# A change to a kernel

A Trainium2 kernel in raw Bass. Each change is traced through the code before it is run; then its result is given, and at the end why.

## The inputs

From the reference program:

~~~python
D_MODEL = 1024
BATCH = 1
SEQ = 1024
DEPTH = 1
D_MIX = D_MODEL
CONV_WIDTH = D_MIX // 2
CONV_K = 3
ATTN_HEADS = 8
HEAD_DIM = 64
ATTN_WIDTH = ATTN_HEADS * HEAD_DIM
IDX_HEADS = 8
IDX_DIM = 64
TOPK_MAX = 256
Q_BLOCK = 128
GROUP_DIM = 64
N_GROUPS = D_MIX // GROUP_DIM
NORM_EPS = 1e-6
NEG_INF = -1e30
IN_SPLIT_SIZES = (CONV_WIDTH, CONV_WIDTH, CONV_WIDTH, CONV_WIDTH,
                  ATTN_WIDTH, ATTN_WIDTH, ATTN_WIDTH, ATTN_WIDTH,
                  IDX_HEADS * IDX_DIM, IDX_DIM, IDX_HEADS)
IN_COLS = sum(IN_SPLIT_SIZES)
kernel_name = "hybrid_shortconv_dsa_alibi_adaln"
_drawn_inputs = setup_inputs
def setup_inputs(seed: int = 0) -> dict:
    key = jax.random.key(seed)
    ks = jax.random.split(key, 12)
    f32 = jnp.float32
    x = jax.random.normal(ks[0], (BATCH, SEQ, D_MODEL), f32)
    c = jax.random.normal(ks[1], (BATCH, D_MODEL), f32)
    w_ada = jax.random.normal(ks[2], (DEPTH, D_MODEL, 3 * D_MODEL), f32) * (0.5 * D_MODEL ** -0.5)
    b_ada = jax.random.normal(ks[3], (DEPTH, 3 * D_MODEL), f32) * 0.02
    w_in = jax.random.normal(ks[4], (DEPTH, D_MODEL, IN_COLS), f32) * (D_MODEL ** -0.5)
    conv_w = jax.random.normal(ks[5], (DEPTH, CONV_K, CONV_WIDTH), f32) * (CONV_K ** -0.5)
    conv_b = jax.random.normal(ks[6], (DEPTH, CONV_WIDTH), f32) * 0.02
    idx_k_gain = 1.0 + 0.02 * jax.random.normal(ks[7], (DEPTH, IDX_DIM), f32)
    idx_k_bias = 0.02 * jax.random.normal(ks[8], (DEPTH, IDX_DIM), f32)
    mix_norm_gain = 1.0 + 0.02 * jax.random.normal(ks[9], (DEPTH, D_MIX), f32)
    w_out = jax.random.normal(ks[10], (DEPTH, D_MIX, D_MODEL), f32) * (D_MIX ** -0.5)
    final_gain = 1.0 + 0.02 * jax.random.normal(ks[11], (D_MODEL,), f32)
    return {"x": x, "c": c, "w_ada": w_ada, "b_ada": b_ada, "w_in": w_in,
            "conv_w": conv_w, "conv_b": conv_b, "idx_k_gain": idx_k_gain,
            "idx_k_bias": idx_k_bias, "mix_norm_gain": mix_norm_gain,
            "w_out": w_out, "final_gain": final_gain}
def setup_inputs(seed=0):
    import zlib
    import numpy as np
    out = dict(_drawn_inputs(seed))
    spreads = {}
    factors = {'conv_b': 8.0,
     'idx_k_gain': 4.777,
     'idx_k_bias': 5.523,
     'mix_norm_gain': 8.0,
     'final_gain': 2.824}
    for name, (base, spread) in spreads.items():
        noise = np.random.default_rng([zlib.crc32(name.encode()), seed]).standard_normal(out[name].shape)
        drawn = base * np.exp(spread * noise) if base else spread * noise
        out[name] = __import__('jax').numpy.asarray(drawn.astype(out[name].dtype))
    for name, factor in factors.items():
        out[name] = (out[name] * factor).astype(out[name].dtype)
    return out
~~~

## The kernel

This version passes the check below. Parts that the changes do not touch are left out, as marked.

~~~python
from contextlib import ExitStack
import concourse.bass as bass
from concourse import mybir
P = 128
S = 1024
DM = 1024
KT = DM // P
NT = S // P
HALF = 512
HD = 64
HEADS = 8
PAIRS = HEADS // 2
CONVW = 512
CT = CONVW // P
TOPK = min(256, S // 4)
SEL0 = TOPK // P
NSEL = NT - SEL0
EPS = 1e-6
NEG = -1e30
DVE_ROWS = 6
SLOPE = [2.0 ** (-8.0 * (i + 1) / HEADS) for i in range(HEADS)]
ATT_SCALE = HD ** -0.5
IDX_SCALE = (HD ** -0.5) * (HEADS ** -0.5)
COL_CB, COL_CC, COL_CX, COL_CZ = 0, 512, 1024, 1536
COL_Q, COL_K, COL_V, COL_AZ = 2048, 2560, 3072, 3584
COL_QI, COL_KI = 4096, 4608
KIW = HD + HEADS
# ... lines 28 to 30 left out
ALU = mybir.AluOpType
ACT = mybir.ActivationFunctionType
N_KI = 0
N_QI = 1
N_CONV = N_QI + HEADS * HD // P
N_ATT = N_CONV + 4 * CT
N_OUT = N_ATT + 4 * PAIRS
N_TILES = N_OUT + KT
BLOCKS = [7, 6, 0, 1, 2, 3, 4, 5]
EARLY = KT - 1
def out_tile(i):
    return (0, 2 * i) if i < 4 else (4, min(BLOCKS[2 * (i - 4):2 * (i - 4) + 2]))
A_CONV = 2 * N_CONV
A_ATT = A_CONV + 8 * CT
# ... lines 45 to 57 left out
ATT_UNIT = attention_units()
def att_tile(kind, pr):
    return N_ATT + 4 * pr + ("qkzv" if pr == 0 else "qzkv").index(kind)
A_OUT = A_ATT + len(ATT_UNIT)
O_VEC, O_MOD, O_GATE = 0, 1, 2
O_CONV = 4
O_ATT = O_CONV + 2 * CT
VW = 2 * HD + 2
V_C, V_BADA, V_CW, V_CB, V_GAIN, V_KG, V_KB, V_ROWS = 0, 8, 32, 44, 48, 56, 57, 58
FILL = [[], *[[j] for j in range(7)], [7, 8], *[[j] for j in range(9, 16)]]
OUT_STEP, LAST_OUT_STEP = 5, 4
PART_STEP = {2 + j: (j // 2, j % 2) for j in range(2 * EARLY)}
SCORE_FILL = {2 + 6 * j: j for j in range(8)}
SIGN_GOAL = S + 1 - 2 * TOPK
MIX_STEP = {0: [0, 1], 1: [2, 3], 4: [4], 5: [5], 6: [6]}
MIX_DVE = [1, 3]
TAKE = {s: ("qzkv"[j // 4], j // 2 % 2) for s in range(16) for j in FILL[s] if j % 2 == 1}
def score_col(t):
    return P * sum(j + 1 for j in range(SEL0, t))
def build(nc, x, c, w_ada, b_ada, w_in, conv_w, conv_b, idx_k_gain, idx_k_bias, mix_gain, w_out, final_gain, out):
    with ExitStack() as ctx:
        def sb(name, shape, dt, stack=ctx):
            return stack.enter_context(nc.sbuf_tensor(name, shape, dt))
        def ps(name, shape):
            return ctx.enter_context(nc.psum_tensor(name, shape, F32))
        def sem(name):
            return ctx.enter_context(nc.semaphore(name))
        def region(spec):
            with ExitStack() as st:
                return [sb(name, shape, dt, st) for name, shape, dt in spec]
        (ada_mod,) = region([("ada_mod", [P, 4, KT, HALF], F32)])
        h_hi = sb("h_hi", [P, KT, S], F32R)
        h_lo = sb("h_lo", [P, KT, S], F32R)
        w_raw = [sb(f"w_raw{i}", [P, KT, P], F32) for i in range(2)]
        w_hi = [sb(f"w_hi{i}", [P, KT, P], F32R) for i in range(2)]
        w_lo = [sb(f"w_lo{i}", [P, KT, P], F32R) for i in range(2)]
# ... lines 94 to 99 left out
        silu_c = sb("silu_c", [P, 3, KT], F32)
        mod = sb("mod", [P, 3 * KT], F32)
# ... lines 102 to 104 left out
        stat = sb("stat", [P, 3, NT], F32)
# ... lines 106 to 129 left out
        (res,) = region([("res", [P, NT, S], F32)])
        sb("region_a", [P, 12 * S + 8], F32)
        h_tmp, k_tmp, ki_hi, ki_lo, rel, dist = region(
            [("h_tmp", [P, 4, HALF], F32), ("k_tmp", [P, S], F32),
             ("ki_hi", [P, S], F32R), ("ki_lo", [P, S], F32R), ("rel", [P, 2, S], F32),
             ("dist", [P, S], F32)])
# ... lines 136 to 144 left out
        out_t, _, fgain, square = region(
            [("out_t", [P, 2, S], F32), ("behind_o_norm", [P, NT * 2 * (VW + HD + 1) - S], F32), ("fgain", [P, DM], F32),
             ("square", [P, 2, S], F32)])
# ... lines 148 to 150 left out
        ps_a = ps("ps_a", [P, 2, HALF])
        ps_l = ps("ps_l", [P, 2, S])
        ps_o = ps("ps_o", [P, 2, HALF])
        rows_in = sem("rows_in")
        x_loaded = [sem("x_loaded0"), sem("x_loaded1")]
        ada_in = [sem(f"ada_in{i}") for i in range(6)]
# ... lines 157 to 160 left out
        w_ready = sem("w_ready")
# ... lines 162 to 166 left out
        silu_done = sem("silu_done")
        ada_summed = sem("ada_summed")
# ... lines 169 to 172 left out
        x_inverse = sem("x_inverse")
        x_scaled = sem("x_scaled")
        x_turned = sem("x_turned")
        h_made = sem("h_made")
        h_high = sem("h_high")
        h_low = [sem("h_low_even"), sem("h_low_odd")]
        ki_done = sem("ki_done")
# ... lines 180 to 207 left out
        first_low = sem("first_low")
        k_twice = sem("k_twice")
# ... lines 210 to 233 left out
        fg_in = sem("fg_in")
        out_turned = sem("out_turned")
        out_added = sem("out_added")
        f_square = sem("f_square")
        f_sum = sem("f_sum")
        f_mean = sem("f_mean")
        f_root = sem("f_root")
        f_inverse = sem("f_inverse")
        f_scaled = sem("f_scaled")
        f_done = sem("f_done")
        f_done_pool = sem("f_done_pool")
        stored = sem("stored")
        block = ctx.enter_context(nc.Block())
        def wait_taken(eng, a):
            eng.wait_ge(taken[a % 2], a // 2 + 1)
        def wait_o_taken(eng, o):
            eng.wait_ge(o_taken[o % 2], o // 2 + 1)
        def wait_mixed(eng, kt):
            if kt in MIX_DVE:
                eng.wait_ge(y_low_dve, MIX_DVE.index(kt) + 1)
            else:
                eng.wait_ge(y_low, kt + 1 - sum(k < kt for k in MIX_DVE))
        def res_block(i):
            return res[:, :, BLOCKS[i] * P:(BLOCKS[i] + 1) * P]
        def own_rows(hh):
            return slice(hh * HD, (hh + 1) * HD)
        def wait_unit_taken(eng, kind, pr):
            for half in range(2):
                wait_taken(eng, ATT_UNIT[kind, pr, half])
        def v_part(half, first):
            return v_cat[:, 4 * half:4 * half + 4, :, first:first + HD]
        def y_rows(kt):
            return y[:, bass.ds(kt, 1), :].rearrange("p a s -> p (a s)")
        def score_of(t):
            return score[:, score_col(t):score_col(t + 1)]
        @block.sync
        def _(sp):
# ... lines 271 to 284 left out
            def load_ada(j):
                dst = ada_mod[:, j, :, :] if j < 4 else ada_gate[:, j - 4, :, :]
                sp.dma_start(dst, wa[:, :, j * HALF:(j + 1) * HALF]).then_inc(ada_in[j], 16)
            def load_w(slot, src, free=None):
                if free is not None:
                    sp.wait_ge(w_ready, free)
                sp.dma_start(w_raw[slot][:, :, 0:src.shape[2]], src).then_inc(w_in_sem[slot], 16)
            for j in range(4):
                load_ada(j)
# ... lines 294 to 299 left out
                load_w(n % 2, wi[:, :, COL_QI + i * P:COL_QI + (i + 1) * P], n - 1)
            def double_keys(pr):
                if pr == 0:
                    sp.wait_ge(first_low, 4)
                else:
                    wait_unit_taken(sp, "k", pr)
                for part in (k_hi[pr % 2], k_lo[pr % 2]):
                    sp.dma_start(part[HD:P, 0, :].bitcast(F32), part[0:HD, 0, :].bitcast(F32)).then_inc(k_twice, 16)
                    sp.dma_start(part[0:HD, 1, :].bitcast(F32), part[HD:P, 1, :].bitcast(F32)).then_inc(k_twice, 16)
            for g in range(CT):
                for j, col in enumerate((COL_CC, COL_CX, COL_CB, COL_CZ)):
# ... lines 311 to 320 left out
            for i in range(8):
# ... lines 322 to 328 left out
                if i == 4:
                    sp.wait_ge(logits_done, 6 * NT)
                    sp.dma_start(res[:, 0:6, :], xt[:, 0:6, :]).then_inc(res_in, 16)
                if i == 6:
                    sp.wait_ge(logits_done, HEADS * NT)
                    sp.dma_start(res[:, 6:NT, :], xt[:, 6:NT, :]).then_inc(res_in, 16)
                    sp.wait_ge(p_turned, HEADS * NT)
                    sp.dma_start(fgain[:], final_gain.rearrange("(a n) -> a n", a=1).to_broadcast([P, DM])).then_inc(fg_in, 16)
            ot = out.rearrange("a (t p) d -> p (a t) d", p=P)
            for t in range(NT):
                if t < DVE_ROWS:
                    sp.wait_ge(f_done, t + 1)
                else:
                    sp.wait_ge(f_done_pool, t - DVE_ROWS + 1)
                sp.dma_start(ot[:, t, :], res[:, t, :]).then_inc(stored, 16)
            sp.wait_ge(stored, 16 * NT)
        def w_low(pool, slot, high, width=P):
            pool.wait_ge(w_high, high)
            nc.gpsimd.tensor_tensor(w_lo[slot][:, :, 0:width], w_raw[slot][:, :, 0:width],
                                    w_hi[slot][:, :, 0:width].bitcast(F32), ALU.subtract).then_inc(w_ready, 1)
        def w_low_n(pool, n):
            w_low(pool, n % 2, n + 1, KIW if n == N_KI else P)
        @block.gpsimd
        def _(pool):
            steps = [0]
            def link(ins):
                steps[0] += 1
                ins.then_inc(const_step, 1)
                pool.wait_ge(const_step, steps[0])
# ... lines 358 to 384 left out
            for g in range(CT):
                def split_ahead(j):
                    w_low(pool, (N_CONV + 2 + j) % 2, g * 4 + (N_CONV + 3 + j))
                def taken_by_act(unit):
                    pool.wait_ge(taken[0], g * 4 + (A_CONV + unit) // 2 + 1)
                    pool.wait_ge(taken[1], g * 4 + (A_CONV + unit) // 2 + 1)
# ... lines 391 to 409 left out
                pool.wait_ge(conv_yz, g * 2 + 1)
                nc.gpsimd.tensor_tensor(y_rows(g), y_rows(g), c_e[:], ALU.mult).then_inc(conv_yz, 1)
                pool.wait_ge(conv_yz, g * 2 + 2)
                pool.wait_ge(o_taken[0], g + (O_CONV // 2 + 1))
                pool.wait_ge(o_taken[1], g + (O_CONV // 2 + 1))
                nc.gpsimd.tensor_tensor(y_rows(g), y_rows(g), c_sd[:], ALU.mult).then_inc(conv_done, 1)
            pool.wait_ge(bisect, 1)
            nc.gpsimd.memset(v_cat[:, :, :, HD:HD + 1].bitcast(F32), 1.0).then_inc(v_ones, 1)
            nc.gpsimd.memset(v_cat[:, :, :, VW - 1:VW].bitcast(F32), 0.0).then_inc(v_ones, 1)
            pool.wait_ge(v_ones, 2)
            def first_low_op(i, dst, raw, high):
                nc.gpsimd.tensor_tensor(dst, raw, high.bitcast(F32), ALU.subtract).then_inc(first_low, 1)
                pool.wait_ge(first_low, i + 1)
            for half in range(2):
                cols = slice(half * HALF, (half + 1) * HALF)
                wait_taken(pool, ATT_UNIT["q", 0, half])
                for hh in range(2):
                    own, other = own_rows(hh), own_rows(1 - hh)
                    first_low_op(2 * half + hh, q_s[0][other, hh, cols], a_raw[own, half, :], q_s[0][own, hh, cols])
            w_low_n(pool, N_ATT + 2)
            for half in range(2):
                cols = slice(half * HALF, (half + 1) * HALF)
                wait_taken(pool, ATT_UNIT["k", 0, half])
                for hh in range(2):
                    own = own_rows(hh)
                    first_low_op(4 + 2 * half + hh, k_lo[0][own, hh, cols], a_raw[own, half, :], k_hi[0][own, hh, cols])
            w_low_n(pool, N_ATT + 3)
            for half in range(2):
                cols = slice(half * HALF, (half + 1) * HALF)
                pool.wait_ge(z_tanh, 2 * half + 2)
                nc.gpsimd.tensor_tensor(y[:, CT, cols], y[:, CT, cols], a_raw[:, half, :], ALU.mult).then_inc(z_gate, 1)
            w_low_n(pool, N_ATT + 4)
            w_low_n(pool, N_ATT + 5)
# ... lines 443 to 452 left out
                                            ALU.subtract).then_inc(y_low, 1)
                if kt >= 3:
                    w_low_n(pool, N_OUT + kt - 1)
            for n in range(N_OUT + 6, N_TILES):
                w_low_n(pool, n)
            pool.wait_ge(fg_in, 16)
            for i in range(NT - DVE_ROWS):
                t = DVE_ROWS + i
                pool.wait_ge(f_scaled, i + 1)
                nc.gpsimd.tensor_tensor(res[:, t, :], res[:, t, :], fgain[:], ALU.mult).then_inc(f_done_pool, 1)
        @block.scalar
        def _(act):
            wait_o_taken(act, O_VEC)
            nc.scalar.activation(silu_c[:, 0, :], vec[:, V_C:V_C + KT], ACT.Tanh, scale=0.5).then_inc(silu_tanh, 1)
            for t in range(NT):
                if t % 4 == 0:
# ... lines 469 to 471 left out
                nc.scalar.activation(rel[:, t % 2, :], x_in[:, t, :], ACT.Square,
                                     accum_out=stat[:, 0, t:t + 1]).then_inc(x_square, 1)
            act.wait_ge(x_mean, 1)
            nc.scalar.activation(stat[:, 1, :], stat[:, 0, :], ACT.Sqrt).then_inc(x_root, 1)
            def w_high_part(slot, loads, width=P):
                act.wait_ge(w_in_sem[slot], loads)
                nc.scalar.activation(w_hi[slot][:, :, 0:width], w_raw[slot][:, :, 0:width], ACT.Copy).then_inc(w_high, 1)
            def w_high_n(n):
                if n < N_TILES:
                    w_high_part(n % 2, 16 * (n // 2 + 1), KIW if n == N_KI else P)
            act.wait_ge(x_inverse, 1)
            for t in range(NT):
                nc.scalar.activation(x_in[:, t, :], x_in[:, t, :], ACT.Copy, scale=stat[:, 2, t:t + 1]).then_inc(x_scaled, 1)
            w_high_n(N_KI)
            w_high_n(N_QI)
            for i in range(2 * KT):
                kt, half = i % KT, i // KT
                act.wait_ge(h_made, i + 1)
                nc.scalar.activation(h_hi[:, kt, half * HALF:(half + 1) * HALF], h_tmp[:, i % 4, :],
                                     ACT.Copy).then_inc(h_high, 1)
            def take_qi(n):
                for half in range(2):
                    act.wait_ge(proj_done, 2 * n + half + 1)
                    for hh in range(2):
                        own = own_rows(hh)
                        nc.scalar.activation(qi_s[own, 2 * (n - N_QI) + hh, half * HALF:(half + 1) * HALF],
                                             ps_a[own, half, :], ACT.Copy).then_inc(qi_high, 1)
                w_high_n(n + 2)
            act.wait_ge(proj_done, 2)
# ... lines 501 to 505 left out
            act.wait_ge(ki_made, 1)
            nc.scalar.activation(ki_hi[:], k_tmp[:], ACT.Copy).then_inc(ki_high, 1)
            take_qi(N_QI + 2)
            take_qi(N_QI + 3)
            def take_conv(unit, dst, scale=1.0):
                nc.scalar.activation(dst[:, (unit % 2) * HALF:(unit % 2 + 1) * HALF], ps_a[:, unit % 2, :], ACT.Copy,
                                     scale=scale).then_inc(taken[unit % 2], 1)
            for i in range(NSEL * HEADS):
                nk = P * (SEL0 + i // HEADS + 1)
                act.wait_ge(scored, i + 1)
                if i >= 2:
                    act.wait_ge(rel_added, i - 1)
                nc.scalar.activation(rel[:, i % 2, 0:nk], ps_l[:, i % 2, 0:nk], ACT.Relu).then_inc(relu_done, 1)
                if i in SCORE_FILL and SCORE_FILL[i] % 2 == 1:
                    unit = SCORE_FILL[i] // 2
                    act.wait_ge(proj_done, A_CONV + unit + 1)
                    take_conv(unit, c_a if unit < 2 else c_b)
                    if unit % 2 == 1:
                        w_high_n(N_CONV + 2 + unit // 2)
            def column(first, g):
                return vec[:, bass.ds(g + first, 1)]
            def conv_w_high(g, j):
                n = N_CONV + j
                w_high_part(n % 2, g * 32 + 16 * (n // 2 + 1))
            def count_last(slot):
                act.wait_ge(cand_ready, slot + 1)
                nc.scalar.activation(sign_out[:], score_of(NT - 1), ACT.Sign, scale=-1.0,
                                     bias=cand[:, NSEL - 1:NSEL].bitcast(F32),
                                     accum_out=cnt[:, NSEL - 1:NSEL]).then_inc(act_counted, 1)
            SLOT = {4: 0, 5: 1, 6: 2, 7: 3, 8: 5, 9: 6, 10: 7, 11: 8}
            def conv_products(g):
# ... lines 537 to 563 left out
            def conv_norm(g):
                for h in range(2):
                    act.wait_ge(conv_stat, g * 2 + (h + 1))
                    nc.scalar.activation(c_sd[:, h * HALF:(h + 1) * HALF], ps_o[:, h, :], ACT.Ln,
                                         bias=eps[:, 0:1]).then_inc(conv_ln, 1)
                for h in range(2):
                    act.wait_ge(conv_ln, g * 2 + (h + 1))
                    nc.scalar.activation(c_sd[:, h * HALF:(h + 1) * HALF], c_sd[:, h * HALF:(h + 1) * HALF], ACT.Exp,
                                         scale=-0.5).then_inc(o_taken[h], 1)
# ... lines 573 to 642 left out
            def turn_high(u):
                nk = P * (u % NT + 1)
                act.wait_ge(p_turned, u + 1)
                nc.scalar.activation(pt_hi[:, 0:nk], ps_l[:, u % 2, 0:nk], ACT.Copy).then_inc(pt_high, 1)
            def softmax_exp(u):
                nk = P * (u % NT + 1)
                act.wait_ge(masked, u + 1)
                nc.scalar.activation(logit[:, u % 2, 0:nk], logit[:, u % 2, 0:nk], ACT.Exp, scale=-1.0,
                                     bias=neg_max[:, u:u + 1]).then_inc(exp_done, 1)
            def copy_low(g):
                act.wait_ge(pv_done, 2 * g + 2)
                if g >= 2:
                    wait_o_taken(act, O_ATT + g - 2)
                nc.scalar.activation(o_low[:, g % 2, :, :],
                                     ps_o[:, g % 2, :].rearrange("p (t n) -> p t n", t=2)[:, :, HD + 1:VW],
                                     ACT.Copy).then_inc(low_copied, 1)
            def square_out(pr):
                wait_o_taken(act, O_ATT + NT * (pr + 1) - 1)
                wait_o_taken(act, O_ATT + NT * (pr + 1) - 2)
                nc.scalar.activation(o_norm.rearrange("p (t e v) -> p t e v", e=2, v=HD), o_raw[:, :, :, 0:HD],
                                     ACT.Square).then_inc(o_square, 1)
            def root_out(pr):
                act.wait_ge(o_var, pr + 1)
                nc.scalar.activation(o_stat[:, 2, :, :], o_stat[:, 1, :, :], ACT.Sqrt,
                                     scale=1.0 / HD).then_inc(o_root, 1)
            def take_part(m, half):
                act.wait_ge(proj_done, ATT_UNIT["part", m, half] + 1)
                wait_mixed(act, m)
                nc.scalar.activation(y[:, m, half * HALF:(half + 1) * HALF], ps_a[:, half, :], ACT.Copy,
                                     scale=mod[:, 2 * KT + m:2 * KT + m + 1]).then_inc(taken[half], 1)
                if half == 1 and m % 2 == 1:
                    w_high_n(N_OUT + m // 2 + 2)
            def mix_high(kt):
                if kt < CT:
                    act.wait_ge(conv_done, kt + 1)
                else:
                    wait_unit_taken(act, "out", kt - CT)
                nc.scalar.activation(h_hi[:, kt, :], y[:, kt, :], ACT.Copy).then_inc(y_high, 1)
# ... lines 681 to 711 left out
            def square_block(m):
                act.wait_ge(out_added, m + 1)
                if m >= 2:
                    act.wait_ge(f_sum, m - 1)
                nc.scalar.activation(square[:, m % 2, :].rearrange("p (t n) -> p t n", n=P),
                                     res_block(m), ACT.Square).then_inc(f_square, 1)
            for h in range(2):
                act.wait_ge(proj_done, A_OUT + h + 1)
                nc.scalar.activation(out_t[:, 0, h * HALF:(h + 1) * HALF], ps_a[:, h, :], ACT.Copy,
                                     scale=mod[:, 2 * KT + BLOCKS[0]:2 * KT + BLOCKS[0] + 1]).then_inc(taken[h], 1)
            for i in range(1, KT):
                if i in (1, 3):
# ... lines 724 to 727 left out
            act.wait_ge(f_mean, 1)
            nc.scalar.activation(stat[:, 1, :], stat[:, 0, :], ACT.Sqrt).then_inc(f_root, 1)
            act.wait_ge(f_inverse, 1)
            for t in range(DVE_ROWS, NT):
                nc.scalar.activation(res[:, t, :], res[:, t, :], ACT.Copy, scale=stat[:, 2, t:t + 1]).then_inc(f_scaled, 1)
        @block.vector
        def _(dve):
            steps = [0]
            def link(ins):
                steps[0] += 1
                ins.then_inc(dve_step, 1)
                dve.wait_ge(dve_step, steps[0])
            V = nc.vector
            dve.wait_ge(pe_small, 1)
            link(V.tensor_copy(vec[:], ps_o[:, 0, 0:V_ROWS]))
            V.tensor_scalar(half_gain[:], vec[:, V_GAIN:V_GAIN + 8], 0.5, None, ALU.mult).then_inc(o_taken[0], 1)
            dve.wait_ge(silu_tanh, 1)
            link(V.scalar_tensor_tensor(silu_c[:, 1, :], silu_c[:, 0, :], 1.0, vec[:, V_C:V_C + KT], ALU.add, ALU.mult))
            V.tensor_scalar(silu_c[:, 0, :], silu_c[:, 1, :], 0.5, None, ALU.mult).then_inc(silu_done, 1)
            def sum_ada(j, weights, partial):
                dve.wait_ge(ada_in[j], 16)
                link(V.tensor_scalar(partial, weights[:, 0, :], silu_c[:, 0, 0:1], None, ALU.mult))
                for kt in range(1, KT):
                    ins = V.scalar_tensor_tensor(partial, weights[:, kt, :], silu_c[:, 0, kt:kt + 1], partial,
                                                 ALU.mult, ALU.add)
                    if kt < KT - 1:
                        link(ins)
                ins.then_inc(ada_summed, 1)
            dve.wait_ge(silu_done, 1)
            sum_ada(0, ada_mod[:, 0, :, :], h_tmp[:, 0, :])
            dve.wait_ge(x_square, NT)
            V.tensor_scalar(stat[:, 0, :], stat[:, 0, :], 1.0 / DM, EPS, ALU.mult, ALU.add).then_inc(x_mean, 1)
            dve.wait_ge(x_root, 1)
            V.reciprocal(stat[:, 2, :], stat[:, 1, :]).then_inc(x_inverse, 1)
            for j in range(1, 4):
                sum_ada(j, ada_mod[:, j, :, :], h_tmp[:, j, :])
            dve.wait_ge(pe_small, 2)
            link(V.tensor_tensor(mod[:, 0:2 * KT], ps_o[:, 1, 0:2 * KT], vec[:, V_BADA:V_BADA + 2 * KT], ALU.add))
            V.tensor_scalar(mod[:, KT:2 * KT], mod[:, KT:2 * KT], 1.0, None, ALU.add).then_inc(o_taken[1], 1)
            wait_o_taken(dve, O_MOD)
            def h_low_odd(i):
                kt, cols = i % KT, slice((i // KT) * HALF, (i // KT + 1) * HALF)
                dve.wait_ge(h_high, i + 1)
                V.tensor_tensor(h_lo[:, kt, cols], h_tmp[:, i % 4, :], h_hi[:, kt, cols].bitcast(F32),
                                ALU.subtract).then_inc(h_low[1], 1)
            for i in range(2 * KT):
                kt = i % KT
                dve.wait_ge(x_turned, i + 1)
                if i >= 4:
                    dve.wait_ge(h_low[i % 2], i // 2 - 1)
                V.tensor_scalar(h_tmp[:, i % 4, :], ps_l[:, i // 2 % 2, (i % 2) * HALF:(i % 2 + 1) * HALF],
                                mod[:, KT + kt:KT + kt + 1], mod[:, kt:kt + 1], ALU.mult, ALU.add).then_inc(h_made, 1)
                if i >= 2 and i % 2 == 0:
                    h_low_odd(i - 1)
            h_low_odd(2 * KT - 1)
            for half in range(2):
                dve.wait_ge(proj_done, half + 1)
                V.tensor_copy(k_tmp[0:KIW, half * HALF:(half + 1) * HALF], ps_a[0:KIW, half, :]).then_inc(taken[half], 1)
            def qi_low(n):
                for half in range(2):
                    cols = slice(half * HALF, (half + 1) * HALF)
                    dve.wait_ge(qi_high, 4 * (n - N_QI) + 2 * half + 2)
                    for hh in range(2):
                        own, head = own_rows(hh), 2 * (n - N_QI) + hh
                        last = V.tensor_tensor(qi_s[own_rows(1 - hh), head, cols], ps_a[own, half, :],
                                               qi_s[own, head, cols].bitcast(F32), ALU.subtract)
                    last.then_inc(taken[half], 1)
# ... lines 795 to 844 left out
            MINE, LAST = NSEL - 1, slice(NSEL - 1, NSEL)
            def reach(j):
                nk = P * (SEL0 + j + 1)
                V.tensor_scalar(rel[:, j % 2, 0:nk], score_of(SEL0 + j), cand[:, j:j + 1].bitcast(F32),
                                0.0, ALU.is_ge, ALU.add, accum_out=cnt[:, j:j + 1]).then_inc(bisect, 1)
# ... lines 850 to 858 left out
            ROUND = MINE + 5
# ... lines 860 to 908 left out
            def gate_out(pr, cols, src):
                return V.scalar_tensor_tensor(y[:, CT + pr, cols], src, half_gain[:, CT + pr:CT + pr + 1],
                                              y[:, CT + pr, cols], ALU.mult, ALU.mult)
# ... lines 912 to 943 left out
            def mask(u):
                t, head = u % NT, u // NT
                nk = P * (t + 1)
                bias = near[:, 2 * P - nk:2 * P] if t < SEL0 else score_of(t)
                dve.wait_ge(logits_done, u + 1)
                if u >= 2:
                    dve.wait_ge(p_turned, u - 1)
                V.tensor_tensor_reduce(logit[:, u % 2, 0:nk], ps_l[:, u % 2, 0:nk], bias, -SLOPE[head], 3e38,
                                       ALU.add, ALU.min, neg_max[:, u:u + 1]).then_inc(masked, 1)
            def turn_low(u):
                nk = P * (u % NT + 1)
                dve.wait_ge(pt_high, u + 1)
                V.tensor_tensor(pt_lo[:, 0:nk], ps_l[:, u % 2, 0:nk], pt_hi[:, 0:nk].bitcast(F32),
                                ALU.subtract).then_inc(pt_low, 1)
            def sum_out(g):
                t0, hh = 2 * g % NT, 2 * g // NT % 2
                dve.wait_ge(low_copied, g + 1)
                if g % NT == 0 and g > 0:
                    dve.wait_ge(o_scaled, g // NT)
                V.tensor_tensor(o_raw[:, t0:t0 + 2, hh, :],
                                ps_o[:, g % 2, :].rearrange("p (t n) -> p t n", t=2)[:, :, 0:HD + 1],
                                o_low[:, g % 2, :, :], ALU.add).then_inc(o_taken[g % 2], 1)
            def variance_out(pr):
                weights = o_raw[:, :, :, HD]
                dve.wait_ge(o_square, pr + 1)
                link(V.tensor_reduce(o_stat[:, 0, :, :], o_norm.rearrange("p (t e v) -> p t e v", e=2, v=HD),
                                     axis=mybir.AxisListType.X, op=ALU.add))
                link(V.scalar_tensor_tensor(o_stat[:, 1, :, :], weights, HD * EPS, weights, ALU.mult, ALU.mult))
                V.tensor_tensor(o_stat[:, 1, :, :], o_stat[:, 1, :, :], o_stat[:, 0, :, :],
                                ALU.add).then_inc(o_var, 1)
            def scale_out(pr):
                dve.wait_ge(o_root, pr + 1)
                link(V.reciprocal(o_stat[:, 3, :, :], o_stat[:, 2, :, :]))
                V.tensor_tensor(o_norm.rearrange("p (t e v) -> p t e v", e=2, v=HD), o_raw[:, :, :, 0:HD],
                                o_stat[:, 3, :, :].unsqueeze(3).to_broadcast([P, NT, 2, HD]),
                                ALU.mult).then_inc(o_scaled, 1)
# ... lines 980 to 1023 left out
            def sum_block(m):
                dve.wait_ge(f_square, m + 1)
                V.tensor_reduce(f_part[:, :, m], square[:, m % 2, :].rearrange("p (t n) -> p t n", n=P),
                                axis=mybir.AxisListType.X, op=ALU.add).then_inc(f_sum, 1)
            def add_block(i):
                dve.wait_ge(out_turned, i + 1)
                V.tensor_tensor(res_block(i), ps_l[:, i % 2, :].rearrange("p (t n) -> p t n", n=P), res_block(i),
                                ALU.add).then_inc(out_added, 1)
            for i in range(1, KT):
                m = BLOCKS[i]
                for h in range(2):
# ... lines 1035 to 1039 left out
                    V.scalar_tensor_tensor(out_t[:, i % 2, cols], ps_a[:, h, :], mod[:, 2 * KT + m:2 * KT + m + 1],
                                           y[:, m, cols], ALU.mult, ALU.add).then_inc(taken[h], 1)
                add_block(i - 1)
                if i >= 2:
# ... lines 1044 to 1048 left out
            link(V.tensor_reduce(stat[:, 0, :], f_part[:], axis=mybir.AxisListType.X, op=ALU.add))
            V.tensor_scalar(stat[:, 0, :], stat[:, 0, :], 1.0 / DM, EPS, ALU.mult, ALU.add).then_inc(f_mean, 1)
            dve.wait_ge(f_root, 1)
            V.reciprocal(stat[:, 2, :], stat[:, 1, :]).then_inc(f_inverse, 1)
            dve.wait_ge(f_inverse, 1)
            dve.wait_ge(fg_in, 16)
            for t in range(DVE_ROWS):
                V.scalar_tensor_tensor(res[:, t, :], res[:, t, :], stat[:, 2, t:t + 1], fgain[:],
                                       ALU.mult, ALU.mult).then_inc(f_done, 1)
        @block.tensor
        def _(pe):
            T = nc.tensor
            pe.wait_ge(const_step, 3)
            pe.wait_ge(rows_in, 9 * 16)
            T.transpose(ps_o[:, 0, 0:V_ROWS], rows[:, :], ident[0:V_ROWS, 0:V_ROWS]).then_inc(pe_small, 1)
            def modulate(j, partial, bank, col):
                pe.wait_ge(ada_summed, j + 1)
                for m in range(HALF // P):
                    last = T.matmul(ps_o[:, bank, col + m:col + m + 1], partial[:, m * P:(m + 1) * P], ones[:],
                                    start=True, stop=True)
                return last
            def turn_x(i):
                kt, half = i % KT, i // KT
                if kt == 0:
                    pe.wait_ge(x_scaled, 4 * half + 4)
                if i >= 4:
                    pe.wait_ge(h_made, i - 3)
                for t in range(4):
                    c0 = (i % 2) * HALF + t * P
                    last = T.transpose(ps_l[:, i // 2 % 2, c0:c0 + P], x_in[:, 4 * half + t, kt * P:(kt + 1) * P],
                                       ident[:])
                last.then_inc(x_turned, 1)
            for j in range(3):
                modulate(j, h_tmp[:, j, :], 1, 4 * j)
            for i in range(4):
                turn_x(i)
            modulate(3, h_tmp[:, 3, :], 1, 12).then_inc(pe_small, 1)
            for i in range(4, 12):
                turn_x(i)
            def project_part(slot, bank, k0, k1, width=P):
                cols = slice(bank * HALF, (bank + 1) * HALF)
                dst = ps_a[0:width, bank, :]
                for kt in range(k0, k1):
                    T.matmul(dst, w_hi[slot][:, kt, 0:width], h_hi[:, kt, cols], start=(kt == 0), stop=False)
                    T.matmul(dst, w_hi[slot][:, kt, 0:width], h_lo[:, kt, cols], start=False, stop=False)
                    last = T.matmul(dst, w_lo[slot][:, kt, 0:width], h_hi[:, kt, cols], start=False, stop=(kt == KT - 1))
                return last
            pe.wait_ge(w_ready, 1)
            for half in range(2):
                for parity in range(2):
                    pe.wait_ge(h_low[parity], 4 * half + 4)
                project_part(0, half, 0, KT, KIW).then_inc(proj_done, 1)
                if half == 0:
                    for i in range(12, 16):
                        turn_x(i)
            def project(n, a):
                pe.wait_ge(w_ready, n + 1)
                for h in range(2):
                    if a >= 2:
                        wait_taken(pe, a + h - 2)
                    project_part(n % 2, h, 0, KT).then_inc(proj_done, 1)
            project(N_QI, 2 * N_QI)
            for h in range(2):
                wait_taken(pe, h)
            pe.wait_ge(h_made, 2 * KT)
            for t in range(NT):
                last = T.transpose(ps_l[:, 0, t * P:t * P + KIW], k_tmp[0:KIW, t * P:(t + 1) * P], ident[0:KIW, 0:KIW])
            last.then_inc(ki_done, 1)
# ... lines 1117 to 1129 left out
            for i in range(NSEL * HEADS):
# ... lines 1131 to 1138 left out
                    T.matmul(dst, qi_s[:, h, tok], ki_hi[:, keys], start=True, stop=False)
                    last = T.matmul(dst, qi_s[:, h, tok], ki_lo[:, keys], start=False, stop=True)
                last.then_inc(scored, 1)
                if i in SCORE_FILL:
                    unit, part = SCORE_FILL[i] // 2, SCORE_FILL[i] % 2
                    if part == 0:
                        pe.wait_ge(w_ready, N_CONV + unit // 2 + 1)
                        wait_taken(pe, A_CONV + unit - 2)
                    last = project_part((N_CONV + unit // 2) % 2, unit % 2, part * KT // 2, (part + 1) * KT // 2)
                    if part == 1:
                        last.then_inc(proj_done, 1)
            pe.wait_ge(const_done, 2)
            with pe.Fori(0, CT) as g:
                for j in range(2, 6):
                    slot = (N_CONV + j) % 2
                    pe.wait_ge(w_ready, g * 4 + (N_CONV + j + 1))
                    for h in range(2):
                        pe.wait_ge(taken[h], g * 4 + ((A_CONV + 2 * j + h - 2) // 2 + 1))
                        project_part(slot, h, 0, KT).then_inc(proj_done, 1)
                    if j == 4:
                        for h in range(2):
# ... lines 1160 to 1163 left out
            def turn_v(pr):
                for h in range(2):
                    wait_taken(pe, ATT_UNIT["v", pr, h])
                    wait_taken(pe, ATT_UNIT["turn", pr, h] - 2)
                    for t in range(4):
                        last = T.transpose(ps_a[:, h, t * P:(t + 1) * P], v_t[:, h * HALF + t * P:h * HALF + (t + 1) * P],
                                           ident[:])
                    last.then_inc(proj_done, 1)
            def turn_norm(pr):
                pe.wait_ge(o_scaled, pr + 1)
                for h in range(2):
                    if pr < PAIRS - 1:
                        wait_taken(pe, ATT_UNIT["out", pr, h] - 2)
                    dst = ps_a[:, h, :] if pr < PAIRS - 1 else ps_l[:, 0, h * HALF:(h + 1) * HALF]
                    for t in range(4):
                        last = T.transpose(dst[:, t * P:(t + 1) * P],
                                           o_norm[:, h * HALF + t * P:h * HALF + (t + 1) * P], ident[:])
                    last.then_inc(*((proj_done, 1) if pr < PAIRS - 1 else (last_turned, 1)))
# ... lines 1182 to 1217 left out
            def project_out(i, second, half, ks, start, stop):
                slot, k0 = (N_OUT + i) % 2, out_tile(i)[0]
                cols, dst = slice(half * HALF, (half + 1) * HALF), ps_a[:, half, :]
                for k in ks:
                    w, kt = 2 * k + second, k0 + k
                    T.matmul(dst, w_hi[slot][:, w, :], h_hi[:, kt, cols], start=(start and k == ks[0]), stop=False)
                    T.matmul(dst, w_hi[slot][:, w, :], h_lo[:, kt, cols], start=False, stop=False)
                    last = T.matmul(dst, w_lo[slot][:, w, :], h_hi[:, kt, cols], start=False, stop=(stop and k == ks[-1]))
                return last
# ... lines 1227 to 1280 left out
            def turn_out(m):
                for h in range(2):
                    wait_taken(pe, A_OUT + 2 * m + h)
                if m >= 2:
                    pe.wait_ge(out_added, m - 1)
                for t in range(NT):
                    last = T.transpose(ps_l[:, m % 2, t * P:(t + 1) * P], out_t[:, m % 2, t * P:(t + 1) * P], ident[:])
                last.then_inc(out_turned, 1)
# ... lines 1289 to 1296 left out
_INS = ["x", "c", "w_ada", "b_ada", "w_in", "conv_w", "conv_b", "idx_k_gain", "idx_k_bias", "mix_norm_gain", "w_out",
        "final_gain"]
def kernel(**inputs):
# ... lines 1300 to 1305 left out
    for name in _INS:
        a = _np.ascontiguousarray(inputs[name])
        arrays[f"in_{name}_dram"] = a
        args.append(nc.dram_tensor(f"in_{name}_dram", a.shape, _mybir.dt.from_np(a.dtype), kind="ExternalInput").ap())
    out = nc.dram_tensor("out_0_dram", (1, S, DM), _mybir.dt.float32, kind="ExternalOutput").ap()
# ... lines 1311 to 1314 left out
~~~

## The check

Each version is built for the chip and then run in the instruction-level simulator with its race detector on. The run must end, and the outputs must be finite and agree with the reference within bounds. A version can fail by a data race, a semaphore race, a deadlock, NaN or inf, wrong values, a read of memory that it has not written, or a refusal by the build. The simulator fills memory that was never written with NaN and refuses most reads of bytes that still belong to an earlier tile. The race detector takes semaphore waits and drains, with what follows from them, as order. Queue order serves between TensorE's matmuls and transposes, except in the row-tile case below; on another engine it does not order a compute instruction's write after an earlier compute instruction's read, whatever the distance. It also counts as data races, when nothing orders them, two engines on one PSUM bank and 32-partition quadrant, reads included; two matmuls from different row tiles of one tiling mode into one bank and quadrant; and two Pool instructions in which different Q7 cores both read or both write the same 16 partitions, the cores being counted from each operand's start partition. A wait on an engine's compute instruction covers its earlier compute instructions. Most reads of SBUF or PSUM bytes last written under another tensor's name are refused, padding included.

## Change 1, to the kernel above

~~~diff
--- before.py
+++ after.py
@@ -17,7 +17,7 @@
 NSEL = NT - SEL0
 EPS = 1e-6
 NEG = -1e30
-DVE_ROWS = 6
+DVE_ROWS = 5
 SLOPE = [2.0 ** (-8.0 * (i + 1) / HEADS) for i in range(HEADS)]
 ATT_SCALE = HD ** -0.5
 IDX_SCALE = (HD ** -0.5) * (HEADS ** -0.5)
@@ -67,7 +67,8 @@
 FILL = [[], *[[j] for j in range(7)], [7, 8], *[[j] for j in range(9, 16)]]
 OUT_STEP, LAST_OUT_STEP = 5, 4
 PART_STEP = {2 + j: (j // 2, j % 2) for j in range(2 * EARLY)}
-SCORE_FILL = {2 + 6 * j: j for j in range(8)}
+SCORE_FILL = 4 * 3 * KT // (NSEL * HEADS)
+SCORE_TAKE = {(unit + 1) * 3 * KT // SCORE_FILL - 1: unit for unit in range(4)}
 SIGN_GOAL = S + 1 - 2 * TOPK
 MIX_STEP = {0: [0, 1], 1: [2, 3], 4: [4], 5: [5], 6: [6]}
 MIX_DVE = [1, 3]
@@ -173,7 +174,7 @@
         x_inverse = sem("x_inverse")
         x_scaled = sem("x_scaled")
         x_turned = sem("x_turned")
-        h_made = sem("h_made")
+        h_made = [sem("h_made_even"), sem("h_made_odd")]
         h_high = sem("h_high")
         h_low = [sem("h_low_even"), sem("h_low_odd")]
         ki_done = sem("ki_done")
@@ -239,9 +240,9 @@
         f_mean = sem("f_mean")
         f_root = sem("f_root")
         f_inverse = sem("f_inverse")
-        f_scaled = sem("f_scaled")
+        f_gained = sem("f_gained")
         f_done = sem("f_done")
-        f_done_pool = sem("f_done_pool")
+        f_done_act = sem("f_done_act")
         stored = sem("stored")
         block = ctx.enter_context(nc.Block())
         def wait_taken(eng, a):
@@ -339,7 +340,7 @@
                 if t < DVE_ROWS:
                     sp.wait_ge(f_done, t + 1)
                 else:
-                    sp.wait_ge(f_done_pool, t - DVE_ROWS + 1)
+                    sp.wait_ge(f_done_act, t - DVE_ROWS + 1)
                 sp.dma_start(ot[:, t, :], res[:, t, :]).then_inc(stored, 16)
             sp.wait_ge(stored, 16 * NT)
         def w_low(pool, slot, high, width=P):
@@ -420,20 +421,23 @@
             def first_low_op(i, dst, raw, high):
                 nc.gpsimd.tensor_tensor(dst, raw, high.bitcast(F32), ALU.subtract).then_inc(first_low, 1)
                 pool.wait_ge(first_low, i + 1)
+            w_low_n(pool, N_ATT + 2)
+            pool.wait_ge(w_ready, N_ATT + 3)
             for half in range(2):
                 cols = slice(half * HALF, (half + 1) * HALF)
                 wait_taken(pool, ATT_UNIT["q", 0, half])
                 for hh in range(2):
                     own, other = own_rows(hh), own_rows(1 - hh)
                     first_low_op(2 * half + hh, q_s[0][other, hh, cols], a_raw[own, half, :], q_s[0][own, hh, cols])
-            w_low_n(pool, N_ATT + 2)
             for half in range(2):
+                if half == 1:
+                    w_low_n(pool, N_ATT + 3)
+                    pool.wait_ge(w_ready, N_ATT + 4)
                 cols = slice(half * HALF, (half + 1) * HALF)
                 wait_taken(pool, ATT_UNIT["k", 0, half])
                 for hh in range(2):
                     own = own_rows(hh)
                     first_low_op(4 + 2 * half + hh, k_lo[0][own, hh, cols], a_raw[own, half, :], k_hi[0][own, hh, cols])
-            w_low_n(pool, N_ATT + 3)
             for half in range(2):
                 cols = slice(half * HALF, (half + 1) * HALF)
                 pool.wait_ge(z_tanh, 2 * half + 2)
@@ -453,13 +457,15 @@
                                             ALU.subtract).then_inc(y_low, 1)
                 if kt >= 3:
                     w_low_n(pool, N_OUT + kt - 1)
-            for n in range(N_OUT + 6, N_TILES):
-                w_low_n(pool, n)
             pool.wait_ge(fg_in, 16)
-            for i in range(NT - DVE_ROWS):
-                t = DVE_ROWS + i
-                pool.wait_ge(f_scaled, i + 1)
-                nc.gpsimd.tensor_tensor(res[:, t, :], res[:, t, :], fgain[:], ALU.mult).then_inc(f_done_pool, 1)
+            for i in range(KT):
+                m = BLOCKS[i]
+                if i in (1, 3):
+                    w_low_n(pool, N_OUT + 6 + i // 2)
+                pool.wait_ge(f_square, i + 1)
+                nc.gpsimd.tensor_tensor(res_block(i), res_block(i),
+                                        fgain[:, m * P:(m + 1) * P].unsqueeze(1).to_broadcast([P, NT, P]),
+                                        ALU.mult).then_inc(f_gained, 1)
         @block.scalar
         def _(act):
             wait_o_taken(act, O_VEC)
@@ -484,9 +490,17 @@
                 nc.scalar.activation(x_in[:, t, :], x_in[:, t, :], ACT.Copy, scale=stat[:, 2, t:t + 1]).then_inc(x_scaled, 1)
             w_high_n(N_KI)
             w_high_n(N_QI)
+            wait_o_taken(act, O_MOD)
             for i in range(2 * KT):
                 kt, half = i % KT, i // KT
-                act.wait_ge(h_made, i + 1)
+                if i % 2 == 1:
+                    act.wait_ge(x_turned, i + 1)
+                    if i >= 4:
+                        act.wait_ge(h_low[1], i // 2 - 1)
+                    nc.scalar.activation(h_tmp[:, i % 4, :], ps_l[:, i // 2 % 2, HALF:S], ACT.Identity,
+                                         scale=mod[:, KT + kt:KT + kt + 1],
+                                         bias=mod[:, kt:kt + 1]).then_inc(h_made[1], 1)
+                act.wait_ge(h_made[i % 2], i // 2 + 1)
                 nc.scalar.activation(h_hi[:, kt, half * HALF:(half + 1) * HALF], h_tmp[:, i % 4, :],
                                      ACT.Copy).then_inc(h_high, 1)
             def take_qi(n):
@@ -516,8 +530,8 @@
                 if i >= 2:
                     act.wait_ge(rel_added, i - 1)
                 nc.scalar.activation(rel[:, i % 2, 0:nk], ps_l[:, i % 2, 0:nk], ACT.Relu).then_inc(relu_done, 1)
-                if i in SCORE_FILL and SCORE_FILL[i] % 2 == 1:
-                    unit = SCORE_FILL[i] // 2
+                if i in SCORE_TAKE:
+                    unit = SCORE_TAKE[i]
                     act.wait_ge(proj_done, A_CONV + unit + 1)
                     take_conv(unit, c_a if unit < 2 else c_b)
                     if unit % 2 == 1:
@@ -728,8 +742,9 @@
             act.wait_ge(f_mean, 1)
             nc.scalar.activation(stat[:, 1, :], stat[:, 0, :], ACT.Sqrt).then_inc(f_root, 1)
             act.wait_ge(f_inverse, 1)
+            act.wait_ge(f_gained, KT)
             for t in range(DVE_ROWS, NT):
-                nc.scalar.activation(res[:, t, :], res[:, t, :], ACT.Copy, scale=stat[:, 2, t:t + 1]).then_inc(f_scaled, 1)
+                nc.scalar.activation(res[:, t, :], res[:, t, :], ACT.Copy, scale=stat[:, 2, t:t + 1]).then_inc(f_done_act, 1)
         @block.vector
         def _(dve):
             steps = [0]
@@ -754,7 +769,6 @@
                         link(ins)
                 ins.then_inc(ada_summed, 1)
             dve.wait_ge(silu_done, 1)
-            sum_ada(0, ada_mod[:, 0, :, :], h_tmp[:, 0, :])
             dve.wait_ge(x_square, NT)
             V.tensor_scalar(stat[:, 0, :], stat[:, 0, :], 1.0 / DM, EPS, ALU.mult, ALU.add).then_inc(x_mean, 1)
             dve.wait_ge(x_root, 1)
@@ -770,14 +784,14 @@
                 dve.wait_ge(h_high, i + 1)
                 V.tensor_tensor(h_lo[:, kt, cols], h_tmp[:, i % 4, :], h_hi[:, kt, cols].bitcast(F32),
                                 ALU.subtract).then_inc(h_low[1], 1)
-            for i in range(2 * KT):
+            for i in range(0, 2 * KT, 2):
                 kt = i % KT
                 dve.wait_ge(x_turned, i + 1)
                 if i >= 4:
-                    dve.wait_ge(h_low[i % 2], i // 2 - 1)
-                V.tensor_scalar(h_tmp[:, i % 4, :], ps_l[:, i // 2 % 2, (i % 2) * HALF:(i % 2 + 1) * HALF],
-                                mod[:, KT + kt:KT + kt + 1], mod[:, kt:kt + 1], ALU.mult, ALU.add).then_inc(h_made, 1)
-                if i >= 2 and i % 2 == 0:
+                    dve.wait_ge(h_low[0], i // 2 - 1)
+                V.tensor_scalar(h_tmp[:, i % 4, :], ps_l[:, i // 2 % 2, 0:HALF], mod[:, KT + kt:KT + kt + 1],
+                                mod[:, kt:kt + 1], ALU.mult, ALU.add).then_inc(h_made[0], 1)
+                if i >= 2:
                     h_low_odd(i - 1)
             h_low_odd(2 * KT - 1)
             for half in range(2):
@@ -1051,10 +1065,9 @@
             dve.wait_ge(f_root, 1)
             V.reciprocal(stat[:, 2, :], stat[:, 1, :]).then_inc(f_inverse, 1)
             dve.wait_ge(f_inverse, 1)
-            dve.wait_ge(fg_in, 16)
+            dve.wait_ge(f_gained, KT)
             for t in range(DVE_ROWS):
-                V.scalar_tensor_tensor(res[:, t, :], res[:, t, :], stat[:, 2, t:t + 1], fgain[:],
-                                       ALU.mult, ALU.mult).then_inc(f_done, 1)
+                V.tensor_scalar(res[:, t, :], res[:, t, :], stat[:, 2, t:t + 1], None, ALU.mult).then_inc(f_done, 1)
         @block.tensor
         def _(pe):
             T = nc.tensor
@@ -1062,7 +1075,7 @@
             pe.wait_ge(rows_in, 9 * 16)
             T.transpose(ps_o[:, 0, 0:V_ROWS], rows[:, :], ident[0:V_ROWS, 0:V_ROWS]).then_inc(pe_small, 1)
             def modulate(j, partial, bank, col):
-                pe.wait_ge(ada_summed, j + 1)
+                pe.wait_ge(ada_summed, j)
                 for m in range(HALF // P):
                     last = T.matmul(ps_o[:, bank, col + m:col + m + 1], partial[:, m * P:(m + 1) * P], ones[:],
                                     start=True, stop=True)
@@ -1072,13 +1085,19 @@
                 if kt == 0:
                     pe.wait_ge(x_scaled, 4 * half + 4)
                 if i >= 4:
-                    pe.wait_ge(h_made, i - 3)
+                    pe.wait_ge(h_made[i % 2], i // 2 - 1)
                 for t in range(4):
                     c0 = (i % 2) * HALF + t * P
                     last = T.transpose(ps_l[:, i // 2 % 2, c0:c0 + P], x_in[:, 4 * half + t, kt * P:(kt + 1) * P],
                                        ident[:])
                 last.then_inc(x_turned, 1)
-            for j in range(3):
+            pe.wait_ge(silu_done, 1)
+            pe.wait_ge(ada_in[0], 16)
+            for m in range(HALF // P):
+                for kt in range(KT):
+                    T.matmul(ps_o[:, 1, m:m + 1], ada_mod[:, 0, kt, m * P:(m + 1) * P], silu_c[:, 0, kt:kt + 1],
+                             start=(kt == 0), stop=(kt == KT - 1))
+            for j in range(1, 3):
                 modulate(j, h_tmp[:, j, :], 1, 4 * j)
             for i in range(4):
                 turn_x(i)
@@ -1093,6 +1112,10 @@
                     T.matmul(dst, w_hi[slot][:, kt, 0:width], h_lo[:, kt, cols], start=False, stop=False)
                     last = T.matmul(dst, w_lo[slot][:, kt, 0:width], h_hi[:, kt, cols], start=False, stop=(kt == KT - 1))
                 return last
+            def project_one(slot, bank, kt, part):
+                w, h = ((w_hi, h_hi), (w_hi, h_lo), (w_lo, h_hi))[part]
+                return T.matmul(ps_a[:, bank, :], w[slot][:, kt, :], h[:, kt, bank * HALF:(bank + 1) * HALF],
+                                start=(kt == 0 and part == 0), stop=(kt == KT - 1 and part == 2))
             pe.wait_ge(w_ready, 1)
             for half in range(2):
                 for parity in range(2):
@@ -1110,7 +1133,8 @@
             project(N_QI, 2 * N_QI)
             for h in range(2):
                 wait_taken(pe, h)
-            pe.wait_ge(h_made, 2 * KT)
+            for parity in range(2):
+                pe.wait_ge(h_made[parity], KT)
             for t in range(NT):
                 last = T.transpose(ps_l[:, 0, t * P:t * P + KIW], k_tmp[0:KIW, t * P:(t + 1) * P], ident[0:KIW, 0:KIW])
             last.then_inc(ki_done, 1)
@@ -1139,13 +1163,13 @@
                     T.matmul(dst, qi_s[:, h, tok], ki_hi[:, keys], start=True, stop=False)
                     last = T.matmul(dst, qi_s[:, h, tok], ki_lo[:, keys], start=False, stop=True)
                 last.then_inc(scored, 1)
-                if i in SCORE_FILL:
-                    unit, part = SCORE_FILL[i] // 2, SCORE_FILL[i] % 2
-                    if part == 0:
+                for j in range(i * SCORE_FILL, (i + 1) * SCORE_FILL):
+                    unit, step = j // (3 * KT), j % (3 * KT)
+                    if step == 0:
                         pe.wait_ge(w_ready, N_CONV + unit // 2 + 1)
                         wait_taken(pe, A_CONV + unit - 2)
-                    last = project_part((N_CONV + unit // 2) % 2, unit % 2, part * KT // 2, (part + 1) * KT // 2)
-                    if part == 1:
+                    last = project_one((N_CONV + unit // 2) % 2, unit % 2, step // 3, step % 3)
+                    if step == 3 * KT - 1:
                         last.then_inc(proj_done, 1)
             pe.wait_ge(const_done, 2)
             with pe.Fori(0, CT) as g:
~~~

### Trace

1. Hunks in order.
 - `DVE_ROWS` 6→5: row split of the final scaling.
 - `SCORE_FILL` becomes a count, and `SCORE_TAKE` is new: conv units in `ps_a` spread over the score loop.
 - `h_made` becomes two semaphores; `f_scaled`/`f_done_pool` become `f_gained`/`f_done_act`, also in the SP store wait.
 - Pool: `w_low_n` of `N_ATT + 2` and `N_ATT + 3` moves ahead of lows of `a_raw`. At the end, the gain goes on by `res_block`, with the last two `w_low_n` inside that loop.
 - ACT: odd `h_tmp` slots from `ps_l`; `SCORE_TAKE`; a wait on `f_gained`.
 - DVE: `sum_ada(0, ...)` removed, even `h_tmp` only, plain final scale.
 - PE: part 0 of `ps_o[:, 1]` straight from `ada_mod`; `modulate` waits `j`; `turn_x` waits per parity; `project_one`; per-parity wait before the key transpose.

2. Score fill numbers. NSEL=6, so 48 steps and `SCORE_FILL` = 96//48 = 2. `SCORE_TAKE` = {11:0, 23:1, 35:2, 47:3}. PE trip 0 does j=0,1 (unit 0, kt 0, parts 0 and 1). Trip 11 does j=22,23, and step 23 increments `proj_done`. Trip 24 starts unit 2 with j=48, and trip 47 ends with j=95. Each take is in the same trip as its finish, after `relu_done`, and PE does not need that take until trip 24 (unit 2 needs unit 0, taken at 11) or trip 36 (unit 3 needs unit 1, taken at 23). No cycle there.

3. Are the flags right? `start` holds only at kt 0 part 0, and `stop` only at kt 7 part 2. The score matmuls between write `ps_l`, another bank, so no `first_mm` clears an open group. Closed.

4. Can the earlier start at trip 0 block? It waits `w_ready` ≥ 6 and `wait_taken(pe, 8)`, i.e. `taken[0]` ≥ 5. ACT issues `w_high_n` for tile 5 in `take_qi(N_QI + 2)`'s line and tile 6 in `take_qi(N_QI + 3)`, both before its score loop. Unit 8 is taken by `qi_low`; its call sits in left-out lines. `scored` 1 is already issued by then, so only a dependence on `scored` 2 would hurt, and nothing printed shows one. The conv Fori then needs `taken[0]` ≥ 7, unit 12, taken at trip 35. Closed on printed lines.

5. `ps_l` banks: a [P, S] slot is 4096 bytes, two banks. Even i reads columns 0:HALF, odd i HALF:S, so DVE and ACT stay in different banks. `turn_x(4)` waits `h_made[0]` ≥ 1 (i=0 read); `turn_x(5)` waits `h_made[1]` ≥ 1; `turn_x(15)` waits `h_made[1]` ≥ 6, i=11, the last user of that bank. Closed.

6. Odd `h_tmp` slots. At i=1 and 3 ACT overwrites partials that `modulate(1)` and `modulate(3)` read. `wait_o_taken(act, O_MOD)` needs `o_taken[1]` ≥ 1, posted by the `mod` add-one after `pe_small` ≥ 2, behind `modulate(3)`; the Trainium skill, TensorE page, has matmuls complete in program order. The same wait makes `mod` readable, since its first writer is under `link`. At i=5 ACT waits `h_low[1]` ≥ 1: `h_low_odd(1)` read slot 1 after `h_high` ≥ 2, which also covers ACT's own copy. At i=15 it waits ≥ 6, `h_low_odd(11)`. The copy after each make waits `h_made[1]` ≥ i//2+1, so ACT's read-after-write is ordered.

7. Does this ring of waits stall? ACT at i=5 needs `h_low_odd(1)`, issued after DVE's make 2, which needs only `x_turned` 3. ACT at i=7 needs `h_low_odd(3)`, issued after make 4. PE's first projection needs `h_low[1]` ≥ 4, i.e. `h_low_odd(7)`, issued after make 8, which needs `x_turned` 9; turns up to 11 precede. The last `h_low_odd(15)` follows the loop. Evens total 8 and odds 8, matching `pe.wait_ge(h_made[parity], KT)`. Closed.

8. `Identity` with [P,1] scale and bias is ACTIVATE's `func(scale * in + bias)`, the former shift and scale. Legal from PSUM to SBUF.

9. `ada_mod` is freed at once, so `h_hi` and `h_lo` (32 KiB each) take its 64 KiB. PE now reads `ada_mod[:, 0]`. It waits `ada_in[0]` ≥ 16 and `silu_done`. The first `h_hi` write follows `h_made[0]`, hence `mod`, hence `pe_small` ≥ 2, hence these matmuls. For m=0..3, eight matmuls into column m sum weight times `silu_c` over kt and partitions: the old value. Groups run one after another; a later `first_mm` clears bits, not data. `ones` is no longer needed there.

10. `ada_summed`: `modulate(1..3)` wait 1..3 and DVE posts 1..3. Parts 4 and 5 use the same helpers, so their counts shift together; their calls are left out.

11. Pool at the first pair. N_ATT=21. `w_low_n(23)` waits `w_high` ≥ 24 before any q low. Does ACT's tile 23 copy need `first_low`? It reuses slot 1 after q's two projections; only the k copies into `a_raw` need q lows. `w_low_n(24)` waits `w_high` ≥ 25, after k's projections, whose half 1 copy needs `first_low` 4, already posted. `take_high` and `copy_raw` are left out, so this rests on that placement. `w_lo` reuse is safe because `w_high` itself must follow the slot's matmuls.

12. Q7 cores: q lows write `other` rows from `own` rows, so partition-to-core ownership differs from `w_low`'s. The added waits `w_ready` ≥ 24 and ≥ 25 separate them. `first_low_op` waits after every op, which covers the other sides.

13. `double_keys(0)` waits only `first_low` ≥ 4, which the q lows reach, yet it reads `k_lo[0]`. Earlier SP waits must cover k lows. Before, `w_ready` 25 came after all k lows; now it comes after half 0 only. If the call relied on 25, half 1 races; if on 26 or more, `z_gate` and all k lows precede that `w_low`. The calling lines are left out, so this stays a possible race, not a shown one.

14. The gain. `pool.wait_ge(fg_in, 16)` now precedes tile N_OUT+6. SP issues `fgain` at i=6 behind `p_turned` 64 and loads needing at most tile N_OUT+5's low, so no cycle. At i=0 Pool needs `f_square` 1, i.e. `out_added` 1; tile N_OUT+6 serves `BLOCKS[4:6]`, and N_OUT+7 (trip 3, after `f_square` 3) serves `BLOCKS[6:8]`. Blocks 0 to 3 need neither.

15. Block i is multiplied after `f_square` i+1, so after the add and the square's read; later adds touch other columns. The broadcast is [P, 8, 128] against `res_block`'s [P, 8, 128], all SBUF. Sums come from squares before the gain, as before.

16. Final scale: DVE t=0..4 and ACT t=5..7 both wait `f_gained` 8 and `f_inverse`. SP waits `f_done` 1..5, then `f_done_act` 1..3. The counts close, and each output row still gets gain times inverse root.

17. Weighing. The rewritten prologue and tail close. The riskiest new access is ACT's write of `h_tmp[:, i % 4, :]`, closed by `act.wait_ge(h_low[1], i // 2 - 1)` and `wait_o_taken(act, O_MOD)`. What remains is the `double_keys(0)` cover of step 13, a possible race. The forecast is a pass.

Verdict before the run: it passes the check (chance of passing: 73 in 100).

### Result

The version failed with a data race.

~~~text
RaceCondition: Single-core race (core 0)
READ(k_lo0) without proper synchronization with prior op WRITE(k_lo0) which is Pool instruction #87, but this READ is only synchronized with Pool instructions through #86. The current op is SDMA packets on HWDGE queue of SP (qSPDynamicHW) engines 0,1,2,3,4,5,6,7,8,9,10,11,12,13,14,15 (#52 on engine 0).
Prior Instruction I-418 :  PL TensorTensor wait:S[taken1]>=23 out=[dt.float32r@k_lo0_set+512:[[2048, 64], [1, 512]]] in=[dt.float32@y_set+7680:[[8192, 64], [1, 512]], dt.float32@k_hi0_set+512:[[2048, 64], [1, 512]]] op=AluOpType.subtract  update:S[first_low]++1
Current Instruction I-130 :  SP DMACopy out=[dt.float32@k_lo0_set+131072:[[2048, 64], [1, 1024]]] in=[dt.float32@k_lo0_set:[[2048, 64], [1, 1024]]] queue=qSPDynamicHW mode=Copy oob_is_err=True cce_op=AluOpType.bypass single_packet=False ant_dge_precooked=False  update:S[k_twice]+=16
~~~

## Trying a fix

Step 13 found it. Pool #87 is `first_low_op(6, ...)`, the half 1 write of `k_lo[0]`; the order through #86 ends at the moved `w_low_n(pool, N_ATT + 3)`. `double_keys(0)` can itself wait for the first eight `first_low` increments, which leaves the moved split alone.

~~~diff
--- before.py
+++ after.py
@@ -302,5 +302,5 @@
             def double_keys(pr):
                 if pr == 0:
-                    sp.wait_ge(first_low, 4)
+                    sp.wait_ge(first_low, 8)
                 else:
                     wait_unit_taken(sp, "k", pr)
~~~

Four q lows and four k lows make eight, so both halves of `k_lo[0]` and the `k_hi[0]` they read are complete before the DMAs. The new risk is a cycle if a load that tile N_ATT + 3 needs follows `double_keys(0)`; order already reaching #86 speaks against it. The remaining k lows need only `taken` and earlier lows. A left-out reader of q lows or `a_raw` that leaned on `w_ready` could still race. Chance of passing: 83 in 100.

The patched version passed the check.

The run confirms that waiting for the first eight increments removes the race and that no cycle arises; the patched version was not run on a chip. It cures the fault and keeps both moved `w_low_n` calls. The `k_hi[0]` copies, issued first, now also wait for the last `k_lo[0]` low. No other printed place needs the same mend.

## Why change 1 failed

The k lows post `first_low` 5 to 8, so a wait for 4 counts only the q lows. Before the change, `w_ready` 25 came after all four k lows, and an SP wait that reached it, likely in a weight load, ordered the copies. The lines that call `double_keys(0)` are left out, so which wait gave this order is inferred from the message, whose order ends at #86.

A chip could be harmed too: DMA and Pool run independently, and the Trainium skill's DMA page gives semaphores as the ordering. No run on a chip shows it. The deciding rule comes from the code's counts and the message.

The trace in hindsight. Step 13 found the right pair and then left it open: "this stays a possible race, not a shown one". Step 17 called ACT's write of `h_tmp` the riskiest new access, named this pair only as what remained, and forecast a pass. The step allowed that a hidden earlier SP wait might reach `w_ready` ≥ 26, though the wait printed in `double_keys` for pair 0 cannot cover any k low.

The printed code leaned against that hope. The diff moved exactly the `w_low_n` that followed the k lows, and `load_w` waits `w_ready` only to free a slot. An explicit wait that names 4 of the 8 q and k increments, beside a moved post that had likely covered the rest, called for a forecast of failure by a data race.

Steps 11 and 14 hold, and the passing run of the patched version bears out their argument that the moved splits and the new tail close no cycle.

To carry over. When an instruction that posts a shared semaphore is moved ahead of writes it used to follow, list each reader of those writes and check that its own wait, or an earlier wait with what follows from it, still covers them all, since the old post may have been the only cover.
